# A change to a kernel

A Trainium2 kernel in Tile. Each change is traced through the code before it is run; then its result is given, and at the end why.

## The reference

~~~python
import jax, jax.numpy as jnp
from jax import lax
import numpy as np
D_MODEL = 1024
BATCH = 1
SEQ = 1024
DEPTH = 1
CHUNK = 64
Q_BLOCK = 128
SB_HEADS = 8
SB_HEAD_DIM = 64
SB_WIDTH = SB_HEADS * SB_HEAD_DIM
HG_HEADS = 4
HG_HEAD_DIM = 128
HG_WIDTH = HG_HEADS * HG_HEAD_DIM
N_BRANCH = 2
D_FF = 4 * D_MODEL
IN_COLS = 3 * SB_WIDTH + 4 * HG_WIDTH + N_BRANCH * D_MODEL
EPS = 1e-6
kernel_name = "hybrid_stickbreak_hgrn2_gated_merge"
def rmsnorm(x, g):
    xf = x.astype(jnp.float32)
    y = xf * lax.rsqrt(jnp.mean(xf * xf, axis=-1, keepdims=True) + EPS)
    return y * g.astype(jnp.float32)
def split_heads(t, n_heads):
    b, s, w = t.shape
    return t.reshape(b, s, n_heads, w // n_heads).transpose(0, 2, 1, 3)
def merge_heads(t):
    b, h, s, d = t.shape
    return t.transpose(0, 2, 1, 3).reshape(b, s, h * d)
def stick_breaking_attention(q, k, v):
    b, h, s, dh = q.shape
    nb = s // Q_BLOCK
    scale = dh ** -0.5
    qb = q.reshape(b, h, nb, Q_BLOCK, dh).transpose(2, 0, 1, 3, 4)
    kpos = jnp.arange(s)
    def block(args):
        qi, i = args
        qpos = i * Q_BLOCK + jnp.arange(Q_BLOCK)
        z = jnp.einsum('bhqd,bhkd->bhqk', qi, k) * scale
        mask = kpos[None, :] < qpos[:, None]
        log_beta = jax.nn.log_sigmoid(z)
        log_rem = jnp.where(mask, log_beta - z, 0.0)
        between = lax.cumsum(log_rem, axis=3, reverse=True) - log_rem
        w = jnp.where(mask, jnp.exp(log_beta + between), 0.0)
        return jnp.einsum('bhqk,bhkd->bhqd', w, v)
    out = lax.map(block, (qb, jnp.arange(nb)))
    return out.transpose(1, 2, 0, 3, 4).reshape(b, h, s, dh)
def hgrn2_chunkwise(q, k, v, log_f):
    b, h, s, dk = q.shape
    dv = v.shape[-1]
    nc = s // CHUNK
    def to_chunks(t):
        return t.reshape(b, h, nc, CHUNK, t.shape[-1]).transpose(2, 0, 1, 3, 4)
    qc, kc, vc, gc = to_chunks(q), to_chunks(k), to_chunks(v), to_chunks(log_f)
    causal = jnp.arange(CHUNK)[:, None] >= jnp.arange(CHUNK)[None, :]
    def step(state, inp):
        qi, ki, vi, gi = inp
        bcum = jnp.cumsum(gi, axis=2)
        diff = bcum[:, :, :, None, :] - bcum[:, :, None, :, :]
        decay = jnp.exp(jnp.where(causal[:, :, None], diff, -jnp.inf))
        scores = jnp.einsum('bhtd,bhsd,bhtsd->bhts', qi, ki, decay)
        o = jnp.einsum('bhts,bhse->bhte', scores, vi) \
            + jnp.einsum('bhtd,bhde->bhte', qi * jnp.exp(bcum), state)
        b_last = bcum[:, :, -1:, :]
        k_dec = ki * jnp.exp(b_last - bcum)
        state = jnp.exp(b_last[:, :, 0, :])[..., None] * state \
            + jnp.einsum('bhsd,bhse->bhde', k_dec, vi)
        return state, o
    s0 = jnp.zeros((b, h, dk, dv), jnp.float32)
    _, o = lax.scan(step, s0, (qc, kc, vc, gc))
    return o.transpose(1, 2, 0, 3, 4).reshape(b, h, s, dv)
def hybrid_layer(x, layer, norm1_g, w_in, b_gate, lb_logits, hg_norm_g, w_o_sb, w_o_hg, w_out,
                 norm2_g, w_ff1, w_ff2):
    f32 = jnp.float32
    xn = rmsnorm(x, norm1_g[layer])
    u = xn @ w_in[layer].astype(f32)
    c = np.cumsum([SB_WIDTH, SB_WIDTH, SB_WIDTH, HG_WIDTH, HG_WIDTH, HG_WIDTH, HG_WIDTH, D_MODEL])
    q_sb, k_sb, v_sb, f_raw, i_hg, q_hg, g_hg, gate_sb, gate_hg = jnp.split(u, list(c), axis=-1)
    o_sb = stick_breaking_attention(split_heads(q_sb, SB_HEADS), split_heads(k_sb, SB_HEADS),
                                    split_heads(v_sb, SB_HEADS))
    o_sb = merge_heads(o_sb)
    lb_all = jnp.cumsum(jax.nn.softmax(lb_logits.astype(f32), axis=0), axis=0)
    lb = lb_all[layer]
    sig = jax.nn.sigmoid(f_raw)
    f = lb + (1.0 - lb) * sig
    log_f = jnp.log(f)
    k_hg = (1.0 - lb) * jax.nn.sigmoid(-f_raw)
    o_hg = hgrn2_chunkwise(split_heads(jax.nn.silu(q_hg), HG_HEADS), split_heads(k_hg, HG_HEADS),
                           split_heads(i_hg, HG_HEADS), split_heads(log_f, HG_HEADS))
    o_hg = rmsnorm(o_hg, hg_norm_g[layer].reshape(HG_HEADS, 1, HG_HEAD_DIM))
    o_hg = merge_heads(o_hg) * jax.nn.silu(g_hg)
    bg = b_gate[layer].astype(f32)
    g_a = jax.nn.sigmoid(gate_sb + bg[:D_MODEL])
    g_b = jax.nn.sigmoid(gate_hg + bg[D_MODEL:])
    merged = g_a * (o_sb @ w_o_sb[layer].astype(f32)) + g_b * (o_hg @ w_o_hg[layer].astype(f32))
    h = x.astype(f32) + merged @ w_out[layer].astype(f32)
    hn = rmsnorm(h, norm2_g[layer])
    a = jnp.square(jax.nn.relu(hn @ w_ff1[layer].astype(f32)))
    h = h + a @ w_ff2[layer].astype(f32)
    return h
def setup_inputs(seed: int = 0) -> dict:
    key = jax.random.key(seed)
    ks = jax.random.split(key, 14)
    f32 = jnp.float32
    def nrm(k, shape, fan_in):
        return jax.random.normal(k, shape, f32) * (fan_in ** -0.5)
    return {
        "x": jax.random.normal(ks[0], (BATCH, SEQ, D_MODEL), f32),
        "norm1_g": 1.0 + 0.05 * jax.random.normal(ks[1], (DEPTH, D_MODEL), f32),
        "w_in": nrm(ks[2], (DEPTH, D_MODEL, IN_COLS), D_MODEL),
        "b_gate": 0.05 * jax.random.normal(ks[3], (DEPTH, N_BRANCH * D_MODEL), f32),
        "lb_logits": 0.5 * jax.random.normal(ks[4], (DEPTH + 1, HG_WIDTH), f32),
        "hg_norm_g": 1.0 + 0.05 * jax.random.normal(ks[5], (DEPTH, HG_WIDTH), f32),
        "w_o_sb": nrm(ks[6], (DEPTH, SB_WIDTH, D_MODEL), SB_WIDTH),
        "w_o_hg": nrm(ks[7], (DEPTH, HG_WIDTH, D_MODEL), HG_WIDTH),
        "w_out": nrm(ks[8], (DEPTH, D_MODEL, D_MODEL), D_MODEL),
        "norm2_g": 1.0 + 0.05 * jax.random.normal(ks[9], (DEPTH, D_MODEL), f32),
        "w_ff1": nrm(ks[10], (DEPTH, D_MODEL, D_FF), D_MODEL),
        "w_ff2": nrm(ks[11], (DEPTH, D_FF, D_MODEL), D_FF),
        "final_g": 1.0 + 0.05 * jax.random.normal(ks[12], (D_MODEL,), f32),
    }
def reference(x, norm1_g, w_in, b_gate, lb_logits, hg_norm_g, w_o_sb, w_o_hg, w_out,
              norm2_g, w_ff1, w_ff2, final_g):
    h = x.astype(jnp.float32)
    for layer in range(DEPTH):
        h = hybrid_layer(h, layer, norm1_g, w_in, b_gate, lb_logits, hg_norm_g, w_o_sb, w_o_hg,
                         w_out, norm2_g, w_ff1, w_ff2)
    return rmsnorm(h, final_g).astype(x.dtype)
_drawn_inputs = setup_inputs
def setup_inputs(seed=0):
    import zlib
    import numpy as np
    out = dict(_drawn_inputs(seed))
    spreads = {}
    factors = {'b_gate': 6.422, 'lb_logits': 2.921, 'hg_norm_g': 3.533}
    for name, (base, spread) in spreads.items():
        noise = np.random.default_rng([zlib.crc32(name.encode()), seed]).standard_normal(out[name].shape)
        drawn = base * np.exp(spread * noise) if base else spread * noise
        out[name] = __import__('jax').numpy.asarray(drawn.astype(out[name].dtype))
    for name, factor in factors.items():
        out[name] = (out[name] * factor).astype(out[name].dtype)
    return out
~~~

## The kernel

This version passes the check below. Parts that the changes do not touch are left out, as marked.

~~~python
from collections import deque
from contextlib import ExitStack
import concourse.bass as bass
import concourse.tile as tile
from concourse import mybir
from concourse._compat import with_exitstack
from concourse.masks import make_identity
F32 = mybir.dt.float32
F32R = mybir.dt.float32r
I32 = mybir.dt.int32
U8 = mybir.dt.uint8
AF = mybir.ActivationFunctionType
# ... lines 13 to 17 left out
T = 1024
D = 1024
NT = T // P
# ... lines 21 to 30 left out
C_F, C_I, C_QH, C_GH = 1536, 2048, 2560, 3072
C_GA, C_GB = 3584, 4608
# ... lines 33 to 50 left out
):
# ... lines 52 to 54 left out
    W_IN, W_OSB, W_OHG, W_OUT = w_in[0], w_o_sb[0], w_o_hg[0], w_out[0]
# ... lines 56 to 79 left out
    def after(ins, earlier):
        if earlier is not None and earlier.ins is not ins.ins:
            tc.add_manual_dep(ins.ins, earlier.ins.name, NOSYNC, reason="issue order")
        return ins
    def open_block(name):
# ... lines 85 to 87 left out
        if name == "main":
            lane.ends.append(lane.last)
# ... lines 90 to 92 left out
    def pe(ins):
        lane = lanes[cur[0]]
        for g in lane.gates:
            after(ins, g)
        lane.last = ins
        return ins
# ... lines 99 to 103 left out
    def load(dst, src):
        last_load[0] = after(nc.sync.dma_start(dst, src), last_load[0])
    last_lo, attended, silu = [None], [None], [None]
    turns = {"on": False, "act": None, "dve": None}
    def in_turn(engine, ins):
        if turns["on"]:
            after(ins, turns[engine])
            turns[engine] = ins
        return ins
    hi_behind = [None]
    def hi_copy(dst, src):
        after(in_turn("act", nc.scalar.copy(dst, src)), hi_behind[0])
    def lo_sub(dst, src, hi):
        return in_turn(
# ... lines 118 to 120 left out
    def hi_lo(h, l, src):
        hi_copy(h, src)
        return lo_sub(l, src, h)
# ... lines 124 to 131 left out
        for _ in range(n):
            matmul(warm[:, 0:P], ident, ident, start=True, stop=True)
    keep_warm(10)
    expo = cpool.tile([P, NT], F32, tag="expo", name="expo")
    nc.gpsimd.memset(expo, -0.5)
    xt = []
    def load_x(tb):
        xt.append(slot(f"x{tb}"))
# ... lines 140 to 157 left out
    def turn_vectors(i, j):
        c0, n = (sum(n for _, n in v) for v in (vectors[:i], vectors[i:j]))
# ... lines 160 to 162 left out
        in_turn("dve", nc.vector.tensor_copy(prm[:, c0 : c0 + n], pt[:, :n]))
# ... lines 164 to 198 left out
    last_evac = [None]
    def token_rstd(src, name, scr):
        ssq = small.tile([P, 1], F32, tag="ssq1", name=f"{name}_ss", bufs=4)
        in_turn(
            "act", after(nc.scalar.activation(scr, src, AF.Square, accum_out=ssq), last_evac[0])
# ... lines 204 to 223 left out
    def norm_transpose(acts, half, b0, n, between=None):
# ... lines 225 to 238 left out
        for kt in range(KT):
# ... lines 240 to 246 left out
            in_turn("act", nc.scalar.activation(hi[:, cs], pb, AF.Identity, scale=g))
            in_turn(
# ... lines 249 to 258 left out
    class Quads:
# ... lines 260 to 264 left out
        def fill(self, q, b0, src, name):
            for kp in range(KT // 2):
# ... lines 267 to 277 left out
                last_evac[0] = after(
                    nc.scalar.copy(
                        self.part(self.raw[q, kp], b0, 2), pb.rearrange("p (k t) -> p k t", k=2)
                    ),
                    last_evac[0],
                )
                if q == 0:
                    self.split(1 + kp // 2, kp % 2, self.raw[q, kp], b0, 2)
        def split(self, i, kp, src, pr=0, n=4):
            if (i, kp) not in self.hl:
                self.hl[i, kp] = tuple(slot(f"sq{n_}{i}{kp}", F32R) for n_ in "hl")
            h, l = (self.part(t, pr, n) for t in self.hl[i, kp])
            self.last_lo = hi_lo(h, l, self.part(src, pr, n))
        def sums(self, pr, n, first=True, then=True):
            r = self.raw
            def tt(out, a, b, op):
                after(
# ... lines 295 to 302 left out
            for kp in range(2):
                if pr == 0 and first:
                    self.s1.append(slot(f"sq1{kp}"))
                if first:
# ... lines 307 to 312 left out
        def sum_form(self, i):
# ... lines 314 to 321 left out
            for kp in range(2):
                self.split(i, kp, src[kp])
        def form(self, i, k, c0=0, n=512):
            h, l = self.hl[i, k // 2]
            c = (k % 2) * 512 + c0
            return h[:, c : c + n], l[:, c : c + n]
    class Unit:
        late = False
# ... lines 330 to 338 left out
        def load(self, upto=None):
            self.raw = self.raw or []
            for i, dmas in list(enumerate(self.pieces))[len(self.raw) : upto]:
# ... lines 342 to 344 left out
                    r = wpool.tile([P, 1024], F32, tag="raw", name=f"{self.name}r{i}")
# ... lines 346 to 349 left out
                self.raw.append(r)
        def split(self, upto=None):
            self.load(upto)
            self.hl = self.hl or []
            for i, r in list(enumerate(self.raw))[len(self.hl) : upto]:
                if self.wide:
                    h = slot(f"{self.name}h{i}", F32R)
                    l = slot(f"{self.name}l{i}", F32R)
                else:
                    h = wpool.tile([P, 1024], F32R, tag="whi", name=f"{self.name}h{i}")
                    l = wpool.tile([P, 1024], F32R, tag="wlo", name=f"{self.name}l{i}")
                lo = after(after(hi_lo(h, l, r), last_lo[0]), attended[0])
                if self.name == "wf1":
                    after(lo, silu[0])
                self.hl.append((h, l))
    def cols_unit(name, parts):
        dmas, c = [], 0
        for mat, c0, n in parts:
            dmas.append((c, n, mat[:, c0 : c0 + n].rearrange("(k p) c -> p k c", p=P)))
            c += n
        return Unit(name, [dmas])
    class Stream:
# ... lines 372 to 376 left out
        def add(self, units, body):
            self.jobs.append((units, body))
            return len(self.jobs)
        def _start(self):
            units, body = self.jobs[self.pos]
            for u in units:
                u.split()
            if (self.pos > 0 or self.eager) and not units[-1].late:
                self.prefetch()
            self.gen = body()
        def prefetch(self):
            nxt = []
            for us, _ in self.jobs[self.pos + 1 :]:
                nxt += [u for u in us if u.hl is None]
                if len(nxt) >= 2:
                    break
            if nxt:
                nxt[0].split()
                nxt[0].split_t()
            if len(nxt) > 1:
                nxt[1].load()
# ... lines 398 to 415 left out
    st = Stream()
    def three(ps, wh, wl, xh, xl, first, last, goes_on=False):
        matmul(ps, wh, xh, start=first, stop=False, skip_group_check=goes_on)
        matmul(ps, wh, xl, start=False, stop=False, skip_group_check=goes_on)
        matmul(ps, wl, xh, start=False, stop=last, skip_group_check=goes_on)
    def proj_half(ps, hl, mov, nk, half, wcol=lambda k: k * P, ts=slice(0, 512)):
        wh, wl = hl
        for kt in range(nk):
# ... lines 424 to 426 left out
            if kt % 2 == 1:
                yield
    def proj_jobs(group, acts):
        def body():
            for half in range(2):
                for name, unit, ep in group:
                    ps = bank(f"{name}_{half}")
                    yield from proj_half(ps, unit.hl[0], acts.mov, KT, half)
                    ep(ps, half)
        return st.add([u for _, u, _ in group], body)
    def token_steps(name, unit, acts, tbs, epilogue, lo_last=False):
        for tb in tbs:
            ps = bank(f"{name}_{tb}")[:, 0:256]
            for lo in (False, True) if lo_last else (None,):
                for kt in range(KT):
                    sh, sl = acts.stat(kt, tb)
                    wh, wl = unit.hl[kt // 4]
                    cs = slice((kt % 4) * 256, (kt % 4 + 1) * 256)
                    if lo is None:
                        three(ps, sh, sl, wh[:, cs], wl[:, cs], kt == 0, kt == KT - 1)
                        if kt == 3:
                            yield
                    elif lo:
                        matmul(ps, sh, wl[:, cs], start=False, stop=kt == KT - 1)
                    else:
                        matmul(ps, sh, wh[:, cs], start=kt == 0, stop=False)
                        matmul(ps, sl, wh[:, cs], start=False, stop=False)
                if lo is False:
                    yield
            epilogue(ps, tb)
            yield
    def wide_unit(name, mat, c0):
        return Unit(
            name,
            [
                [
                    (
                        0,
                        256,
                        mat[k * 512 : (k + 1) * 512, c0 : c0 + 256].rearrange(
# ... lines 467 to 474 left out
    xn = Acts("xn")
    def norm1(tbs):
        for tb in tbs:
            t = xt[tb]
            r = token_rstd(t, f"n1_{tb}", slot(f"n1scr{tb}"))
            in_turn(
# ... lines 481 to 484 left out
    def v_epilogue(quad):
        def ep(ps, tb):
# ... lines 487 to 490 left out
            hi_lo(V[:, tb % 2, :, 0, :], V[:, tb % 2, :, 1, :], src)
        return ep
# ... lines 493 to 495 left out
    def qk_epilogue(h):
        def ep(ps, half):
# ... lines 498 to 507 left out
        return ep
    def v_unit(quad):
        return wide_unit(f"wv{quad}", W_IN, C_V + quad * 256)
    def v_job(quad):
        unit = v_unit(quad)
        return st.add(
            [unit], lambda: token_steps(f"pjv{quad}", unit, xn, range(NT), v_epilogue(quad))
# ... lines 515 to 518 left out
    def first_job():
        name, u_qk, ep = qk_item(0)
        u_v = v_unit(0)
        def body():
            v_ep = v_epilogue(0)
            for half, parts in enumerate((((0, 2), (2, 2)), ((0, 4),))):
                ps = bank(f"{name}_{half}")
                for b0, n in parts:
                    ts = slice(b0 * P, (b0 + n) * P)
                    yield from proj_half(ps[:, ts], u_qk.hl[0], xn.mov, KT, half, ts=ts)
                    if b0 + n == 4:
                        ep(ps, half)
                    if half == 0 and b0 > 0:
                        st.prefetch()
                    tb = 4 * half + b0
                    yield from token_steps("pjv0", u_v, xn, range(tb, tb + n), v_ep, tb == 0)
        return st.add([u_qk], body), u_qk, u_v
    j_first, u_qk0, u_v0 = first_job()
    j_qk = {0: j_first}
    for h in range(1, NHS):
        j_qk[h] = proj_jobs([qk_item(h)], xn)
# ... lines 540 to 544 left out
    lastsel, turn_lo = [None], [None]
    def scores(h, qb):
# ... lines 547 to 551 left out
        for s0 in range(0, nk, step):
# ... lines 553 to 555 left out
            for i, Q in enumerate((QH, QL)):
# ... lines 557 to 563 left out
            c0, e = int(s0 == 0), m - (s0 + m == nk)
            nc.scalar.activation(
                rm[:, s0 + c0 - 1 : s0 + m - 1], z[:, c0:m], AF.Sigmoid, scale=-0.125
            )
            nc.scalar.activation(bt[:, s0 : s0 + e], z[:, :e], AF.Sigmoid, scale=0.125)
# ... lines 569 to 573 left out
    def weights(h, qb):
        nk = (qb + 1) * P
        bt, rm = zs[h, qb]
        cut = qb == NT - 1
        parts = ((512, nk - 1), (0, 512)) if cut else ((0, nk - 1),)
        for i, (a, b) in enumerate(parts):
# ... lines 580 to 588 left out
            if i == 1 or (qb == 5 and h in (2,)):
                after(sc, turn_lo[0])
            m = mul(bt[:, a:b], bt[:, a:b], rm[:, a:b])
            if qb == 5:
                after(m, turn_lo[0])
    def turn(h, qb, between):
# ... lines 595 to 610 left out
        if par == 0:
            for t in tiles[-1]:
                after(nc.gpsimd.memset(t[:, (nkb - 1) % 4, qs].bitcast(F32), 0.0), lastsel[0])
        order = list(enumerate(tiles))
        for i, (th, tl) in order[::-1] if qb == NT - 1 else order:
# ... lines 616 to 618 left out
            if qb == NT - 1 and i == 0:
# ... lines 620 to 625 left out
            turn_lo[0] = hi_lo(
# ... lines 627 to 630 left out
    def values(h, qc):
# ... lines 632 to 649 left out
        nc.scalar.copy(tmp[r : r + DHS, :], po[other : other + DHS, :])
# ... lines 651 to 662 left out
    def f_epilogue(h):
        def ep(ps, half):
            pp, k = hg_slot(h, "pp", half), hg_slot(h, "k", half)
            nc.scalar.activation(k, ps, AF.Sigmoid, scale=-1.0)
# ... lines 667 to 670 left out
            nc.vector.tensor_scalar(
                out=pp,
                in0=pp,
                scalar1=oml[:, h : h + 1],
                scalar2=lb[:, h : h + 1],
                op0=ALU.mult,
                op1=ALU.add,
            )
        return ep
    def i_job(h):
        unit = wide_unit(f"wi{h}", W_IN, C_I + h * P)
        def ep(ps, tb):
            for j in range(2):
# ... lines 684 to 690 stand in the diff
            nc.scalar.activation(t, ps, AF.Sigmoid)
            silu[0] = mul(t, ps, t)
        return ep
    j_hg = {}
    def hg_jobs(h):
        for key, c0, ep in (
            ("f", C_F, f_epilogue(h)),
            ("q", C_QH, silu_epilogue(h, "q")),
            ("g", C_GH, silu_epilogue(h, "g")),
        ):
            if key == "g" and h % 2 == 0:
                i_job(h)
            u = cols_unit(f"w{key}{h}", [(W_IN, c0 + h * P, P)])
            j_hg[h] = proj_jobs([(f"pj{key}{h}", u, ep)], xn)
# ... lines 705 to 708 left out
    def make_masks():
# ... lines 710 to 716 left out
        def add_mask(l, m_if):
# ... lines 718 to 724 left out
            masks.append(m)
# ... lines 726 to 735 left out
    def hg_levels(h):
        dec, k, q = (hg[h, n] for n in ("pp", "k", "q"))
        sc = hg[h, "sc"] = slot(f"sc{h}")
        def scores_of(name):
            open_block("main")
            banks = []
            for half in range(2):
                S = bank(f"{name}_{half}")
                for c in range(4):
                    cs = slice((4 * half + c) * P, (4 * half + c + 1) * P)
                    matmul(S[:, c * P : (c + 1) * P], k[:, cs], q[:, cs], start=True, stop=True)
                banks.append(S)
            return banks
        def pairs_of(name, n, *products):
# ... lines 750 to 756 stand in the diff
            open_block("main")
            banks = []
            for c0 in range(0, n, 512):
                S = bank(f"{name}_{c0}")
                matmul(S, ones, h_[:, c0 : c0 + 512], start=True, stop=False)
                matmul(S, ones, l_[:, c0 : c0 + 512], start=False, stop=True)
                banks.append(S)
            return banks
        def blocks_of(t, H):
            return t.rearrange("p (n two h) -> p n two h", two=2, h=H)
        def lay(mask, S, H):
            right = sc.rearrange("p (c n two h) -> p c n two h", c=NT, two=2, h=H)[:, :, :, 1]
            m = blocks_of(mask, H)[:, :, 1].unsqueeze(1).to_broadcast([P, NT, P // (2 * H), H])
            nc.vector.copy_predicated(
                right, m, S.rearrange("p (c n h) -> p c n h", c=NT, h=H)
            )
        pairs = pairs_of(f"sd{h}", T, (k, q, 0))
        for _, cs in halves():
            mul(q[:, cs], q[:, cs], dec[:, cs])
        yield
        for l in range(7):
            H = 1 << l
# ... lines 779 to 795 left out
            else:
                open_block("main")
                S = bank(f"sl{h}_{l}")
                for i, s0 in enumerate(c * P + b for c in range(NT) for b in blocks):
# ... lines 800 to 806 left out
            for half_, cs in halves():
                kv, qv, dv = (blocks_of(t[:, cs], H) for t in (k, q, dec))
                left, right = (dv[:, :, i, H - 1 : H] for i in range(2))
                mul(kv[:, :, 0, :], kv[:, :, 0, :], right.to_broadcast([P, n, H]))
                mul(qv[:, :, 1, :], qv[:, :, 1, :], left.to_broadcast([P, n, H]))
                hg_level[0] = mul(right, right, left)
# ... lines 813 to 817 left out
            elif l == 2:
                for m, S in zip(masks[-2:], sums):
# ... lines 820 to 827 left out
            else:
                for i, b in enumerate(blocks):
                    src = S[0:H].rearrange("p (c b t) -> p c b t", c=NT, t=H)[:, :, i, :]
                    nc.scalar.copy(chunks(sc)[b : b + H, :, b + H : b + 2 * H], src)
            yield
    def hg_tail(h):
        dec, k, q, g, v, sc = (hg.pop((h, n)) for n in ("pp", "k", "q", "g", "v", "sc"))
        fc = small.tile([P, NT], F32, tag="fc", name=f"fc{h}")
# ... lines 836 to 838 left out
        for half in range(2):
# ... lines 840 to 844 left out
            nc.scalar.copy(ktk[:, half * 512 : half * 512 + n * P], pk[:, : n * P])
        yield
# ... lines 847 to 868 left out
        yield
        ons = []
        for half in range(2):
# ... lines 872 to 874 left out
            on = slot_n(f"hon{h}_{half}", 512)
# ... lines 876 to 881 left out
            for j in range(4):
                js = slice(j * P, (j + 1) * P)
                nc.scalar.activation(on[:, js], po[:, js], AF.Square, accum_out=ssq[:, j : j + 1])
            rstd = inv_rms(ssq, 4, 1.0 / P, f"hn{h}_{half}")
            mul(chunks(on), chunks(po), rstd.unsqueeze(2).to_broadcast([P, 4, P]))
            ons.append(on)
            yield
        for half, cs in halves():
# ... lines 890 to 902 left out
            yield
        ohg[h] = g
    class Split:
# ... lines 906 to 908 left out
        def put(self, i, src, behind=None):
            h, l = slot(f"{self.name}h{i}", F32R), slot(f"{self.name}l{i}", F32R)
            after(hi_lo(h, l, src), behind)
# ... lines 912 to 925 left out
    def add(out, a, b):
        return nc.vector.tensor_tensor(out=out, in0=a, in1=b, op=ALU.add)
# ... lines 928 to 937 left out
    def out_weight_sums():
# ... lines 939 to 941 left out
        for op, ways in ((ALU.bypass, plain), (ALU.add, summed)):
            for i, src in ways:
                for r in range(4):
                    rs = slice(r * P, (r + 1) * P)
                    after(nc.gpsimd.dma_start(tw[i][rs], src[rs], accum_op=op), lastsel[0])
                    yield
    def gate_bias(which, cb):
        return prm[:, BG + which * KT + cb : BG + which * KT + cb + 1]
    def gate_cols(which, cb):
        c0 = (C_GA, C_GB)[which] + cb * P
        return slice(c0, c0 + P)
    class RawUnit(Unit):
        late = True
# ... lines 955 to 960 left out
        def split(self):
            if self.hl is not None:
                return
            self.load()
            ra, rb = self.raw
            h, l = (
                wpool.tile([P, 1024], F32R, tag=t, name=f"{self.name}{t}") for t in ("whi", "wlo")
            )
            hi_lo(h, l, ra)
            sub(rb, ra, rb)
            sub(rb[:, 512:], rb[:, 512:], rb[:, 0:512])
            self.hl = [(h, l)]
        def split_t(self):
            if len(self.hl) == 1:
                t = slot(f"{self.name}t", F32R)
                self.hl.append((t[:, 0:512], t[:, 512:]))
                hi_lo(*self.hl[1], self.raw[1][:, 512:])
    raw_units = [RawUnit(cb) for cb in range(KT)]
    def raw_job(cb):
        u = raw_units[cb]
        def steps_of(ps, wt, w0, half_, k0, start):
            wh, wl = u.hl[wt]
            for k in range(4):
                c = (w0 + k) * P
                xh, xl = xn.mov(k0 + k, half_)
# ... lines 986 to 988 left out
                if k % 2 == 1:
                    yield
        def body():
            p1, p14, g1 = (half(f"{n}_{cb}") for n in ("p1", "p14", "g1"))
            ps, p4 = bank(f"pga{cb}"), bank(f"pgq{cb}")
            if cb >= 6:
                load_g1(cb - 6)
            yield from steps_of(ps, 0, 0, 0, 0, True)
            hi_behind[0] = nc.scalar.copy(p1, ps)
            nc.scalar.dma_start(pd[cb][:, 0, :], p1)
            if cb == 0:
                u.split_t()
            st.prefetch()
            hi_behind[0] = None
            yield from steps_of(p4, 1, 0, 1, 4, True)
            add(p14, p1, p4)
            if cb == 3 or cb == KT - 1:
                whole_input(1, int(cb == KT - 1))
            nc.gpsimd.dma_start(pd[cb][:, 1, :], p14)
            yield from steps_of(ps, 0, 4, 0, 4, False)
            nc.scalar.activation(g1, ps, AF.Sigmoid, bias=gate_bias(0, cb))
            nc.scalar.dma_start(gd[cb], g1)
            if cb >= 4:
                a_sb.put(cb - 4, osb[cb - 4])
        return st.add([u], body)
# ... lines 1014 to 1019 left out
    def whole_input(i, j):
        for kp in range(2):
            h, l = (t.bitcast(F32) for t in xn.t[i, 2 * j + kp])
            nc.gpsimd.dma_start(l, h, accum_op=ALU.add)
            whole[i, j, kp] = l
    def sum_forms():
        raw = whole
        def split(m, kp, src):
            forms[m, kp] = tuple(slot(f"gs{n}{m}{kp}", F32R) for n in "hl")
            hi_lo(*forms[m, kp], src)
        for j in range(2):
            whole_input(0, j)
        yield from range(WAIT)
        s1, s2 = {}, {}
        for kp in range(2):
            s1[kp], s2[kp] = slot(f"gs1{kp}"), slot(f"gs2{kp}")
            ins = add(s1[kp], raw[1, 0, kp], raw[1, 1, kp])
            if kp == 0:
                after(ins, hg_sum[0])
            yield
            sub(s2[kp], s1[kp], raw[0, 0, kp])
            yield
            split(6, kp, s2[kp])
            yield
        for kp in range(2):
            split(5, kp, s1[kp])
            yield
        for kp in range(2):
            s3 = slot(f"gs3{kp}")
            sub(s3, raw[0, 0, kp], raw[1, 0, kp])
            yield
            split(7, kp, s3)
            yield
        gp[0].load()
        gp[0].load_sums()
        for kp in range(2):
            s4 = slot(f"gs4{kp}")
            sub(s4, raw[0, 1, kp], s2[kp])
            yield
            split(3, kp, s4)
            yield
        yield from range(4)
        gp[0].split()
    def sb_job(cp):
        src = W_OSB[:, cp * 256 : (cp + 1) * 256].rearrange("(k p) c -> p k c", p=P)
        unit = Unit(f"wo0{cp}", [[(0, 256, src)]])
        def body():
            if cp == 0:
                side.append(sum_forms())
            for j in range(2):
                cb = 2 * cp + j
                if 1 < cb + 1 < KT:
                    load_g1(cb + 1)
                g1 = g1r[cb]
                for i, cs in halves():
                    ps = bank(f"pys{cb}_{i}")
                    for _ in proj_half(
                        ps, unit.hl[0], a_sb.mov, 4, i, lambda k: k * 256 + j * P
                    ):
                        next(side[0], None)
                        yield
                    if i == 0:
                        mul(g1, ps, g1)
                        nc.gpsimd.dma_start(yd[cb][:, i, :], g1)
                    else:
                        y = half(f"ys{cb}")
                        nc.scalar.copy(y, ps)
                        nc.scalar.dma_start(yd[cb][:, i, :], y)
        return st.add([unit], body)
    j_raw = []
    hg_jobs(1)
    j_raw.append(raw_job(0))
    hg_jobs(2)
    j_raw.append(raw_job(1))
    j_raw.append(raw_job(2))
# ... lines 1095 to 1097 left out
    class GatePair:
# ... lines 1099 to 1103 left out
                wpool.tile([P, 1024], F32, tag="raw", name=f"wg{cb}r{i}") for i in range(2)
# ... lines 1105 to 1122 left out
        def split(self, behind=None):
            cb = self.cb
            r0, r1 = self.raw
            s0, s1 = slice(0, 512), slice(512, 1024)
            sub(r0[:, s0], r0[:, s1], r0[:, s0])
            sub(r1[:, s0], r1[:, s1], r0[:, s0])
            h, l = (
                wpool.tile([P, 1024], F32R, tag=t, name=f"{t}g{cb}") for t in ("whi", "wlo")
            )
            after(hi_lo(h, l, r1), behind)
            self.w = {6: (h[:, s0], l[:, s0]), 3: (h[:, s1], l[:, s1])}
            sub(r0[:, s1], r1[:, s1], r0[:, s1])
            h, l = (slot(f"tg{n}{cb}", F32R) for n in "hl")
            after(hi_lo(h, l, r0), behind)
            self.w.update({5: (h[:, s0], l[:, s0]), 7: (h[:, s1], l[:, s1])})
            h, l = (half(f"wo{n}{cb}", F32R) for n in "hl")
            hi_lo(h, l, self.wo)
            self.hg = h, l
        def product(self, i, ps, start):
            open_block("fill")
            wh, wl = self.w[i]
            for k in range(4):
                c = k % 2 * 512
                xh, xl = (t[:, c : c + 512] for t in forms[i, k // 2])
                ws = slice(k * P, (k + 1) * P)
                three(ps, wh[:, ws], wl[:, ws], xh, xl, start and k == 0, k == 3, True)
# ... lines 1149 to 1151 left out
            for _ in proj_half(ps, self.hg, a_hg.mov, 4, i):
                pass
            return ps
        def gate(self, t, which):
            nc.scalar.activation(t, t, AF.Sigmoid, bias=gate_bias(which, self.cb))
        def x6(self):
            self.X = bank(f"gX{self.cb}")
            self.product(6, self.X, True)
            self.u2 = half(f"gu{self.cb}")
            self.u2_sum = add(self.u2, self.p[:, 0:512], self.X)
        def y5(self):
            self.Y = bank(f"gY{self.cb}")
            self.product(5, self.Y, True)
# ... lines 1165 to 1172 stand in the diff
        def late_half(self):
            ps = self.hg_product(1)
            p1, p14, y = self.p[:, 0:512], self.p[:, 512:1024], self.y[:, 512:1024]
            mul(y, y, p14)
            mul(p1, p1, ps)
            add(y, y, p1)
            self.out(1, y)
        def y3(self):
            self.product(3, self.Y, False)
            add(self.u2, self.u2, self.Y)
            self.gate(self.u2, 1)
        def early_half(self):
            ps = self.hg_product(0)
# ... lines 1186 to 1189 left out
        def out(self, i, y):
            kp, j = self.cb // 2, self.cb % 2
            if i == 0:
                if (0, kp) not in mgs.t:
                    mgs.make(0, kp)
                hi_lo(*(t[:, j * 512 : (j + 1) * 512] for t in mgs.t[0, kp]), y)
# ... lines 1196 to 1215 left out
    def gates():
        for v, n, m in zip(gates_in, gates_in[1:] + [None], gates_in[2:] + [None] * 2):
            v.x6()
            v.y5()
            if n:
                n.split(v.u2_sum)
# ... lines 1222 to 1224 left out
            else:
                out_form["11"].split()
# ... lines 1227 to 1230 left out
    hres = []
# ... lines 1232 to 1234 left out
    def norm2_token(tb):
        hsrc[tb] = slot(f"hn{tb}")
        parts = 2 if tb == NT - 1 else 1
        cuts = [slice(i * D // parts, (i + 1) * D // parts) for i in range(parts)]
        sums = []
        for i, cs in enumerate(cuts):
            ssq = small.tile([P, 1], F32, tag="ssq1", name=f"n2_{tb}_ss{i}", bufs=4)
            after(
                nc.scalar.activation(
                    hsrc[tb][:, cs], hres[tb][:, cs], AF.Square, accum_out=ssq
                ),
                last_evac[0],
            )
            sums.append(ssq)
        r = inv_rms(sums, 1, 1.0 / D, f"n2_{tb}")
        yield
        for cs in cuts:
            turn_dve(
                nc.vector.scalar_tensor_tensor(
                    out=hsrc[tb][:, cs], in0=hres[tb][:, cs], scalar=r, in1=g2b[0][:, cs],
                    op0=ALU.mult, op1=ALU.mult,
                )
            )
        hd[tb] = dram(f"hd{tb}", [P, D])
        after(nc.gpsimd.dma_start(hd[tb], hres[tb]), last_power[0])
    def out_unit(name, src):
        pieces = [src[i * 256 : (i + 1) * 256, :].rearrange("(k p) c -> p k c", p=P) for i in range(2)]
# ... lines 1262 to 1279 stand in the diff
            c = k % 2 * 512
            sh, sl = (t[:, c + tb * P : c + (tb + 1) * P] for t in merged[a][k // 2])
            wh, wl = (t[:, c : c + 512] for t in out_form[w].hl[k // 2])
            three(ps, sh, sl, wh, wl, start and k == 0, k == 3, True)
    def rows(tb):
        return slice((tb + 4) % NT * P, ((tb + 4) % NT + 1) * P)
    left, right = slice(0, 512), slice(512, 1024)
    oW, oX, oY = {}, {}, {}
    def turn_dve(ins):
        in_turn("dve", ins)
    def out_start():
        merged["11"] = [mgs.t[0, kp] for kp in range(2)]
        merged["12"] = [mgs.t[0, kp] for kp in range(2, 4)]
        for tb in range(NT):
            hres.append(slot(f"h{tb}"))
        for tb in range(4):
            load(hres[4 + tb], X[rows(4 + tb), :])
            if tb == 0:
# ... lines 1298 to 1311 stand in the diff
            turn_dve(add(h, h, oW[tb]))
            if tb == 0:
                out_operands(["3"])
            if tb == 1:
                out_operands(m=["3"])
        for tb in range(4):
            oX[tb] = bank(f"pwX{tb}")
            out_product(oX[tb], "2", "2", tb, True)
            h = hres[4 + tb][:, right]
            turn_dve(sub(h, h, oX[tb]))
            nc.gpsimd.dma_start(hres[tb], X[rows(tb), :], accum_op=ALU.add)
            if tb == 0:
                out_operands(["4"])
            if tb == 1:
                out_operands(m=["a"])
        for tb in range(4):
            out_product(oX[tb], "3", "3", tb, False)
            h = hres[tb][:, right]
            turn_dve(sub(h, h, oX[tb]))
            if tb == 0:
                out_operands(["1"])
            if tb == 1:
                out_operands(m=["1"])
            if tb > 1:
                pairs[tb - 2].load()
        for tb in range(4):
            u = pairs[tb % 2]
            (u.split if tb < 2 else u.sums)()
            out_product(oX[tb], "a", "4", tb, False)
            h = hres[tb][:, left]
            turn_dve(add(h, h, oX[tb]))
            if tb == 2:
                out_operands(["22"])
            if tb == 3:
                out_operands(m=["4"])
    def out_block_done(tb):
# ... lines 1348 to 1352 left out
        h = hres[tb][:, right]
# ... lines 1354 to 1359 left out
    class UpPair:
        def __init__(self, j):
            self.j = j
        def load(self):
            self.raw = []
            for i in range(2):
# ... lines 1366 to 1368 left out
                    r = wpool.tile([P, 1024], F32, tag="raw", name=f"w1_{self.j}r{i}")
# ... lines 1370 to 1372 left out
                self.raw.append(r)
        def split(self):
            j = self.j
            r0, r1 = self.raw
            if j == 3:
                c_ = slot(f"b11{j}", F32R).rearrange("p (n k c) -> p n k c", n=2, k=4)
                c_h, c_l = c_[:, 0], c_[:, 1]
            else:
                c_h, c_l = (
                    half(f"b11{n}{j}", F32R).rearrange("p (k c) -> p k c", k=4) for n in "hl"
                )
            hi_lo(c_h, c_l, r0[:, :, 0:P])
            d_h, d_l = (
                wpool.tile([P, 1024], F32R, tag=t, name=f"{t}u{j}").rearrange(
                    "p (k c) -> p k c", k=4
                )
                for t in ("whi", "wlo")
            )
            hi_lo(d_h, d_l, r1)
            self.w = {
                1: (c_h, c_l),
                2: (d_h[:, :, 0:P], d_l[:, :, 0:P]),
                3: (d_h[:, :, P:], d_l[:, :, P:]),
            }
# ... lines 1397 to 1403 left out
        def sum_hi(self, i):
# ... lines 1405 to 1410 left out
            return nc.scalar.copy(h, self.raw[i])
# ... lines 1412 to 1416 left out
            self.sum_lo(i)
        def product(self, i, ps, start, stop=False, c0=0, n=512, ks=range(4)):
            open_block("fill")
            wh, wl = self.w[i]
            for k in ks:
                xh, xl = hn.form(i, k, c0, n)
                three(
                    ps[:, c0 : c0 + n], wh[:, k], wl[:, k], xh, xl, start and k == 0, k == 3, True
                )
        def put(self, m, t, n=1):
            dst = ad[self.j // 2][:, m - 1 : m - 1 + n, self.j % 2, :]
            nc.sync.dma_start(dst, t.rearrange("p (m t) -> p m t", m=n))
        def w1(self, c0=0, n=512):
            if c0 == 0:
# ... lines 1431 to 1437 stand in the diff
                self.a11 = half(f"a11_{self.j}")
                relu_square(self.a11, self.W)
                self.put(3, self.a11)
        def x6(self):
            self.X = bank(f"pX{self.j}")
            self.product(6, self.X, True)
            self.u2 = half(f"u2_{self.j}")
            add(self.u2, self.p1, self.X)
        def y5(self):
            self.Y = bank(f"pY{self.j}")
            self.product(5, self.Y, True)
        def x7(self):
            self.product(7, self.X, False)
            self.a22 = half(f"a22_{self.j}")
            add(self.a22, self.p1, self.X)
            add(self.a22, self.a22, self.Y)
            relu_square(self.a22, self.a22)
            self.put(4, self.a22)
        def x4(self):
            self.product(4, self.X, False, True)
            add(self.p1, self.p1, self.X)
            self.s12 = slot(f"s12_{self.j}")
            add(self.s12[:, 0:512], self.a11, self.a22)
            relu_square(self.p1, self.p1)
        def x4_end(self):
            add(self.s12[:, 512:1024], self.p1, self.a22)
            self.put(1, self.s12, 2)
            sub(self.p1, self.p1, self.a11)
            self.put(6, self.p1)
        def y3(self):
            self.product(3, self.Y, False, True)
            add(self.u2, self.u2, self.Y)
# ... lines 1470 to 1477 left out
    def prepare(j):
        if j < NPAIR:
            u = pairs[j]
            u.load()
            u.split()
# ... lines 1483 to 1485 left out
    def mlp_up():
# ... lines 1487 to 1492 left out
        u.w1()
# ... lines 1494 to 1501 left out
        for j in range(3, NPAIR):
            o, v = pairs[j - 1], pairs[j]
            prepare(j + 1)
            v.w1()
# ... lines 1506 to 1538 left out
    def half_ssq(tb, n):
        ssq = small.tile([P, 1], F32, tag=f"fss{n}", name=f"fss{tb}_{n}", bufs=8)
        scr = half(f"fsc{tb}_{n}")
        nc.scalar.activation(
            scr, hres[tb][:, n * 512 : (n + 1) * 512], AF.Square, accum_out=ssq
# ... lines 1544 to 1553 left out
    def finish_tokens(tb, earlier=None):
# ... lines 1555 to 1557 left out
        parts = 2 if tb == NT - 1 else 1
# ... lines 1559 to 1562 left out
        ):
            if tb % 2 == 1 and n == 0:
                nc.scalar.mul(y[:, cs], hres[tb][:, cs], r)
            else:
                after(
                    nc.vector.scalar_tensor_tensor(
                        out=y[:, cs], in0=hres[tb][:, cs], scalar=r, in1=gfb[0][:, cs],
# ... lines 1570 to 1573 left out
            q = nc.gpsimd if tb % 2 == 0 else nc.scalar if tb == NT - 1 and n == 0 else nc.sync
# ... lines 1575 to 1586 left out
        s_, raw = {}, {}
        for m, b0, b1, _ in GROUPS[gi]:
# ... lines 1589 to 1592 left out
                    t = wpool.tile([P, 1024], F32, tag="raw", name=f"w2_{i}{q}")
# ... lines 1594 to 1604 left out
    def down_split(i):
# ... lines 1606 to 1608 left out
        s_, raw = din.pop(i)
        ops[i] = []
        for n_, (m, b0, b1, sign) in enumerate(GROUPS[gi]):
# ... lines 1612 to 1623 left out
            hi_lo(th, tl, src)
            sh, sl = (two_rows(slot(f"s{n}{tag}", F32R)) for n in "hl")
            hi_lo(sh, sl, s_[m])
            ops[i].append((m, sh, sl, th, tl))
# ... lines 1628 to 1637 left out
    def land(m, tb):
        for q, sign in LANDS[m]:
            h = hres[2 * tb + int(q[0]) - 1]
            cs = slice((int(q[1]) - 1) * 512, int(q[1]) * 512)
            ins = (add if sign > 0 else sub)(h[:, cs], h[:, cs], pmb[m, tb])
        return ins
    def mlp_down():
        for i, (gi, c) in enumerate(steps):
# ... lines 1646 to 1656 left out
            else:
# ... lines 1658 to 1664 left out
                finish_tokens(NT - 1)
            if i < NT - 1:
                for tb in (0, 1) if i == 0 else (i + 1,):
                    hres[tb] = slot(f"hb{tb}")
                    load(hres[tb], hd[in_half(tb)])
# ... lines 1670 to 1672 left out
            if last and c < 4:
# ... lines 1674 to 1677 left out
                mul(hres[2 * c + 1][:, 0:512], hres[2 * c + 1][:, 0:512], gfb[0][:, 0:512])
    for tb in (0, 1):
# ... lines 1680 to 1686 left out
    for tb in range(3, NT):
        load_x(tb)
    load_vectors(1, 6)
    turns["on"] = True
    norm1((0, 1))
    turn_vectors(0, 1)
    u_qk0.split()
    open_block("main")
    keep_warm(3)
    norm_transpose(xn, 0, 0, 2, lambda: keep_warm(2))
    st.advance(4, 1)
    u_v0.split()
    norm1((2, 3))
    st.advance(3, 1)
    norm_transpose(xn, 0, 2, 2)
    st.advance(5, 1)
    norm1(range(4, NT))
    st.advance(4, 1)
    norm_transpose(xn, 1, 0, 4)
    turns["on"] = False
    turn_vectors(1, 6)
    lower_bounds()
    st.advance(11, j_qk[0])
    scores(*items[0])
    weights(*items[0])
    st.advance(1, j_qk[0])
    scores(*items[1])
    st.finish(j_qk[0])
# ... lines 1715 to 1719 left out
    for i, it in enumerate(items):
        if i + 1 < len(items):
            weights(*items[i + 1])
        if i + 2 < len(items):
            st.finish(j_qk[items[min(i + 4, len(items) - 1)][0]])
# ... lines 1725 to 1728 left out
        st.advance(want - done, j_hg[1])
        done = want
        before = ready.popleft() if ready else None
# ... lines 1732 to 1735 left out
        if i == len(items) - 2:
            attended[0] = turn_lo[0]
        if it[1] != NT - 1:
            between()
        if r:
            ready.append(r)
# ... lines 1742 to 1744 left out
    st.finish(j_hg[0])
    FILL = (3.75, 3.3, 2.8, 2.6, 3)
    owed = 0.0
    for h in range(NHG + 1):
# ... lines 1749 to 1752 left out
        while going:
            going = False
            for g in (lev, tail):
                if next(g, StopIteration) is not StopIteration:
                    going = True
                    owed += FILL[h]
                    st.advance(int(owed), upto)
                    owed -= int(owed)
        if h + 1 < NHG:
            st.finish(j_hg[h + 1])
# ... lines 1763 to 1765 left out
    st.finish(j_sb[3])
    gates_in[1].load()
    gates()
    first = pairs[:2]
    turns["on"], turns["act"], turns["dve"] = True, None, None
    out_start()
    g2b[0] = slot("g2b")
    load(g2b[0], norm2_g[0].partition_broadcast(P))
    sides = {}
    def norm_from(tb):
        sides[tb] = norm2_token(tb)
        next(sides[tb])
    def norm_to(tb):
        for _ in sides[tb]:
            pass
    for tb in range(NT):
        out_block_done(tb)
        norm_from(tb)
# ... lines 1784 to 1794 stand in the diff
    hn.fill(1, 2, hsrc, "hn")
    first[0].w2()
    first[1].w2()
    for u in first:
        last_evac[0] = after(u.sum_hi(1), last_evac[0])
    hn.sums(2, 2, then=False)
    first[0].sum_lo(1)
    hn.sum_form(6)
    after(first[1].sum_lo(1), hn.last_lo)
    for u in first:
        u.x6()
    first[0].sum_split(0)
    hn.sum_form(5)
    first[1].sum_hi(0)
    after(first[1].sum_lo(0), hn.last_lo)
    for u in first:
        u.y5()
    hn.sum_form(7)
    for u in first:
        u.x7()
    hn.sums(0, 4, first=False)
    hn.sum_form(4)
    pairs[2].split()
# ... lines 1818 to 1826 left out
def kernel(**inputs):
# ... lines 1828 to 1834 left out
    for name in _INS:
        a = _np.ascontiguousarray(inputs[name])
        arrays[f"in_{name}_dram"] = a
        args.append(
            nc.dram_tensor(
# ... lines 1840 to 1842 left out
    for i, (shape, dtype) in enumerate(_OUTS):
        dt = _mybir.dt.from_np(_np.dtype(dtype))
        args.append(nc.dram_tensor(f"out_{i}_dram", shape, dt, kind="ExternalOutput").ap())
# ... lines 1846 to 1850 left out
~~~

## The check

Each version is built for the chip and then run in the instruction-level simulator with its race detector on. The run must end, and the outputs must be finite and agree with the reference within bounds. A version can fail by a data race, a semaphore race, a deadlock, NaN or inf, wrong values, a read of memory that it has not written, or a refusal by the build. The simulator fills memory that was never written with NaN and refuses most reads of bytes that still belong to an earlier tile. Tile gives a tile its slot at its first write; tiles of one tag take their slots in the order in which the code first writes them, while other ready work may be reordered; a deadlock over slots is found when the kernel is built.

## Change 1, to the kernel above

~~~diff
--- before.py
+++ after.py
@@ -684,7 +684,13 @@
                 if tb == 0:
                     hg[h + j, "v"] = slot(f"v{h + j}")
                 nc.scalar.copy(hg[h + j, "v"][:, tb * P : (tb + 1) * P], ps[:, j * P : (j + 1) * P])
-        return st.add([unit], lambda: token_steps(f"pji{h}", unit, xn, range(NT), ep))
+        unit.late = h == 0
+        def body():
+            for i, _ in enumerate(token_steps(f"pji{h}", unit, xn, range(NT), ep)):
+                yield
+                if unit.late and i == 3:
+                    st.prefetch()
+        return st.add([unit], body)
     def silu_epilogue(h, key):
         def ep(ps, half):
             t = hg_slot(h, key, half)
@@ -750,7 +756,7 @@
             t, h_, l_ = (slot_n(f"{name}_{x}", n, d) for x, d in zip("xhl", (F32, F32R, F32R)))
             for (a, b, w), (i, cs) in zip(products, halves()):
                 mul(t[:, cs].rearrange("p (n c) -> p n c", c=w) if w else t[:, 0:n], a, b)
-            after(hi_lo(h_, l_, t), attended[0] if "sd0" in name else None)
+            after(hi_lo(h_, l_, t), turn_lo[0] if "sd0" in name else None)
             return name, n, h_, l_
         def sums_of(pairs):
             name, n, h_, l_ = pairs
@@ -1165,8 +1171,8 @@
         def x7(self):
             self.product(7, self.X, False)
             p1, p14 = self.p[:, 0:512], self.p[:, 512:1024]
+            add(p1, p1, self.Y)
             add(p1, p1, self.X)
-            add(p1, p1, self.Y)
             add(p14, p14, self.X)
             self.gate(p1, 1)
             self.gate(p14, 0)
@@ -1262,18 +1268,25 @@
         return Unit(f"wout{name}", [[(0, 512, t)] for t in pieces], wide=True)
     out_form = {"11": out_unit("11", out_block(0, 0))}
     merged = {}
-    def out_operands(w=(), m=(), raw=()):
+    def out_operands(w=(), m=(), behind=False):
         for n in w:
             out_form[n] = out_unit(n, tw[int(n)] if len(n) == 1 else out_block(int(n[0]) - 1, int(n[1]) - 1))
             out_form[n].split()
         for n in m:
             merged[n] = []
+            raw = []
             for kp in range(2):
                 r = slot(f"m{n}r{kp}")
                 load(r.rearrange("p (k t) -> p k t", k=2), fd[n][kp])
                 h, l = slot(f"m{n}h{kp}", F32R), slot(f"m{n}l{kp}", F32R)
-                hi_lo(h, l, r)
                 merged[n].append((h, l))
+                raw.append(r)
+            def split(n=n, raw=raw):
+                for (h, l), r in zip(merged[n], raw):
+                    hi_lo(h, l, r)
+            if behind:
+                return split
+            split()
     def out_product(ps, a, w, tb, start):
         open_block("fill")
         for k in range(4):
@@ -1298,14 +1311,18 @@
                 out_operands(["21"])
             oW[tb] = bank(f"pwW{tb}")
             out_product(oW[tb], "11", "11", tb, True)
-            nc.scalar.activation(hres[tb][:, right], oW[tb], AF.Identity, scale=-1.0)
-            nc.scalar.copy(hres[tb][:, left], oW[tb])
+            for ins in (
+                nc.scalar.activation(hres[tb][:, right], oW[tb], AF.Identity, scale=-1.0),
+                nc.scalar.copy(hres[tb][:, left], oW[tb]),
+            ):
+                in_turn("act", ins)
             h = hres[4 + tb][:, right]
             turn_dve(sub(h, h, oW[tb]))
             if tb == 0:
                 out_operands(["2"])
             if tb == 1:
-                out_operands(m=["2"])
+                m2 = out_operands(m=["2"], behind=True)
+        m2()
         for tb in range(4):
             out_product(oW[tb], "12", "21", tb, False)
             h = hres[4 + tb][:, left]
@@ -1431,7 +1448,8 @@
                 self.W = bank(f"pW{self.j}")
                 self.p1 = half(f"p1_{self.j}")
             self.product(1, self.W, True, False, c0, n)
-            last_evac[0] = nc.scalar.copy(self.p1[:, c0 : c0 + n], self.W[:, c0 : c0 + n])
+            if c0 + n == 512:
+                last_evac[0] = nc.scalar.copy(self.p1, self.W)
         def w2(self, c0=0, n=512, ks=range(4)):
             self.product(2, self.W, False, True, c0, n, ks)
             if c0 + n == 512:
@@ -1784,11 +1802,14 @@
         if tb > 0:
             norm_to(tb - 1)
         if tb in (4, 6):
+            turns["on"] = tb == 4
             hn.fill(0, tb - 4, hsrc, "hn")
+            turns["on"] = True
     turns["on"] = False
     pairs[2].load()
+    first[0].w1(0, 256)
     hn.fill(1, 0, hsrc, "hn")
-    first[0].w1()
+    first[0].w1(256, 256)
     norm_to(NT - 1)
     first[1].w1()
     hn.sums(0, 2, then=False)
~~~

### Trace

1. The hunks, in order.
 - (a) `i_job`: `unit.late` is true for h = 0, and the body calls `st.prefetch()` at i == 3. It touches the wpool tags `whi`, `wlo`, `raw`.
 - (b) `pairs_of`: the order edge for sd0 goes to `turn_lo[0]` instead of `attended[0]`.
 - (c) `GatePair.x7`: the adds of Y and X to p1 are swapped.
 - (d) `out_operands`: the splits of m operands can be handed back as a closure.
 - (e) `out_start`: the two ScalarE evacuations of `oW[tb]` join the act turn, and the split of "2" is deferred to `m2()` after the loop.
 - (f) `UpPair.w1`: one copy of the whole of `self.W` to `self.p1`, made only when c0 + n == 512.
 - (g) tail: turns are off for the fill at tb 6; `first[0].w1(0, 256)` stands before `hn.fill(1, 0, ...)` and `first[0].w1(256, 256)` after it.

2. Hunk (a). `token_steps` with `lo_last=False` yields at kt == 3 and after the epilogue, so each tb gives two yields. Index 0 and 1 belong to tb 0, and 2 and 3 to tb 1. At i = 3 the wrapper has yielded and is resumed, then `st.prefetch()` runs. Does any job lose its operands when `_start` skips the prefetch? `_start` calls `u.split()` for every unit of the job, and `Unit.split` calls `self.load(upto)` and enumerates only what `self.hl` lacks, so a missed prefetch is repaired there. The current unit comes from `wide_unit`; its halves are not shown with `wide`, but they stay referenced by `unit.hl` in either case. The next unit splits while the current one is still to be read for six more token blocks. The earlier form prefetched before all eight, so the new point adds no longer overlap between current and next operands. `late` as an instance attribute overrides the class attribute only for this unit. The step closes on `u.split()`.

3. Hunk (b). `turn_lo[0]` is set in `turn` by `hi_lo`, which returns the result of `lo_sub`. `pairs_of` for "sd0" runs in `hg_levels(0)`, after the loop over items in the code. The edge points from a later instruction to an earlier one and carries no data. The operands are fresh `slot_n` tiles whose dependencies Tile tracks itself. No cycle comes from a backward edge alone.

4. Hunk (c). p1 + Y + X against p1 + X + Y is a change of rounding only. X at that point holds products 6 and 7, since `self.product(7, self.X, False)` precedes both adds; Y holds product 5 in both orders. `p14` still adds X afterwards. All three are `add` on VectorE with one PSUM input each. Closed.

5. Hunks (d) and (e). Who writes `merged["2"]` before `out_product(oX[tb], "2", "2", tb, True)`? At tb = 1 the two raw tiles are loaded and (h, l) pairs appended. `raw` is a fresh list per n and is bound as a default argument, so `split` sees both tiles. `m2()` follows the fourth trip and precedes both the oW "12" loop and the oX loop. The writes come before the reads. No printed read of `merged["2"]` falls within trips 2 and 3 of the first loop, which use "11".

6. In trips 2 and 3 the tiles newly written are `hres[2]` and `hres[3]`, plus the loads into `hres[6]` and `hres[7]`; the two h/l pairs of "2" now take their slots after them. The allocator behind `slot` is left out, so its count cannot be formed; the first writes of those four tiles depend on no reader of the h/l tiles, and nothing printed turns this into a cycle. `in_turn("act", ins)` adds an edge to the previous act instruction in code order, hence backward. The activation still precedes the copy.

7. Hunk (g), turns. At tb = 6, `turns["on"] = False` removes only ordering edges from `hi_lo` in `Quads.split`; Tile keeps the data dependencies. On return to True, `turns["act"]` is an older instruction, and an edge to it is again backward. Closed.

8. Hunk (g), operands of the first half. Product 1 reads `hn.form(1, k, 0, 256)`, i.e. columns (k % 2) * 512 .. + 256 of `hl[1, k // 2]`. `fill(0, b0, ...)` does `self.split(1 + kp // 2, kp % 2, ...)` for b0 = 0 and b0 = 2. With kp = 0, 1 that writes `hl[1, 0]` and `hl[1, 1]`, blocks 0 to 3. Both fills ran at tb 4 and tb 6. So all 512 columns exist before `w1(0, 256)`. The weights `self.w[1]` come from `split`, called in `out_start` for tb < 2. No unwritten read.

9. Hunk (f), the bank. `w1(0, 256)` makes `self.W` and `self.p1`. `product(1, W, True, False, 0, 256)` runs four k, with the first matmul of k = 0 carrying start=True on `ps[:, 0:256]`. Then columns 0 to 255 hold product 1 with bits set. `w1(256, 256)` keeps the same W because `if c0 == 0` is false. Its k = 0 again carries start=True, now on `ps[:, 256:512]`. What does that start do to columns 0 to 255? The Trainium skill, in "PSUM — Partial Sum Buffer", states that the first matmul of a group clears the written-bits of the whole 2 KiB bank in the quadrants it writes, whichever columns it outputs. 512 fp32 columns are exactly one bank, and both outputs cover the same partitions. So bits 0 to 255 are cleared while their data stay.

10. Is the copy to p1 harmed? `nc.scalar.copy(self.p1, self.W)` reads data, not bits. Columns 0 to 255 still hold product 1 and columns 256 to 511 hold theirs, so p1 is right. The copy comes after both halves in code and before `w2`; Tile orders it on the bank.

11. Is W itself still needed as an accumulator? Yes: `first[0].w2()` calls `self.product(2, self.W, False, True, c0, n, ks)` with c0 = 0, n = 512, so no matmul has start. In its first matmul, columns 256 to 511 have their bit set and add onto product 1. Columns 0 to 255 have it clear, and the same page says such a matmul overwrites there and sets the bit. The remaining eleven matmuls add normally. W ends as product 2 alone in columns 0 to 255, and product 1 + product 2 in columns 256 to 511.

12. Could a check or another write rescue it? `product` passes True for `goes_on`, which becomes `skip_group_check`, so the group check is off. The `matmul` helper's body is left out; the start value is handed to it as True in both calls. Other split uses of one bank, such as `first_job` with `ps[:, ts]`, finish each column range before the next start and never accumulate onto it later, so they do not contradict this. `first[1].w1()` uses the full width and is sound.

13. Size of the error. `relu_square(self.a11, self.W)` takes the bad columns; `a11` goes to `put(3, ...)`, into `s12` and out of `p1` in `x4_end`. For pair 0 and 256 tokens, half of the contraction over the model width is missing from one block. After squaring and the down projection this is a large finite difference on those tokens.

14. Weighing. Hunks (a) to (e) and the turn change show no fault in printed lines, with slot pressure open but unsupported. The second start in one bank, followed by an accumulating `w2` over both halves, fails on every schedule, since TensorE writes run in program order. The run is expected to end with finite outputs that disagree with the reference.

Verdict before the run: it gives wrong values (chance of passing: 10 in 100).

### Result

The version gave wrong values.

~~~text
output 0 (1, 1024, 1024): relative error 4.273e-02 (under 2e-2 is asked for); farthest at (0, 536, 21): 0.7475228905677795 for 0.22792425751686096
~~~

## Trying a fix

Steps 9 to 11 found it. The relative error 4.273e-02 comes from `first[0].w1(256, 256)`; the farthest point, token 536, is column 24 under `rows(0)`, inside the damaged columns 0 to 255. The repair must leave one start per accumulation of `self.W`, made by the first half.

~~~diff
--- before.py
+++ after.py
@@ -1448,5 +1448,5 @@
                 self.W = bank(f"pW{self.j}")
                 self.p1 = half(f"p1_{self.j}")
-            self.product(1, self.W, True, False, c0, n)
+            self.product(1, self.W, c0 == 0, False, c0, n)
             if c0 + n == 512:
                 last_evac[0] = nc.scalar.copy(self.p1, self.W)
~~~

The start at `c0 == 0` clears the bits of the whole bank, so the second half overwrites columns 256 to 511 at k = 0 and adds afterwards. All 512 bits are then set and `w2` adds everywhere. Full-width calls keep their start. The remaining risk is that a first write without start to fresh columns is refused, or that a second value fault lay hidden; the location of the error makes the latter unlikely. Chance of passing: 93 in 100.

The patched version passed the check.

The run confirms the cause in the simulator; the patched version was not run on a chip. The patch cures the fault: full-width calls keep their start, and the second half finds its bits clear, overwrites, and leaves those of the first half set. The write without start that the forecast held open was accepted. Nothing of the change is given up. The other hunks passed together with it, and no run tested one alone.

## Why change 1 failed

The deciding rule is that of the Trainium skill's page "PSUM — Partial Sum Buffer": a start clears the written-bits of the whole bank in its quadrants and leaves the data. Before the change, `first[0].w1()` covered all 512 columns with one start, so `w2` found every bit set. The page reports the rule as measured on trn2, with no error raised, so a chip would also give wrong numbers (not run).

The trace in hindsight. The forecast was right, by the right cause. Steps 9 and 11 decided it, and both hold. Step 6 rested on the allocator behind `slot`, and step 12 on the `matmul` helper; both are left out. The patched version passed with every other hunk in place, so the slot pressure that steps 6 and 14 left open brought no failure in the simulator, nor did the prefetch point, the turn edges or the deferred split of "2". The farthest error lies among the 256 tokens of step 13.

To carry over. When matmul groups write column ranges of one bank in the same quadrants, check that no start is issued there while a range written earlier is still to be accumulated onto; giving start only to the first range issued is one way.
